# A change to a kernel

A Trainium2 kernel in raw Bass. Each change is traced through the code before it is run; then its result is given, and at the end why.

## The inputs

From the reference program:

~~~python
D_MODEL = 2048
BATCH = 1
SEQ = 256
DEPTH = 1
DEC_BATCH = 8
DEC_SEQ = 1
PAST_LEN = 2048
PAGE_SIZE = 128
N_MEM = 256
CHUNK = 128
GMLP_GROUPS = 6
GMLP_GROUP_DIM = 128
GMLP_WIDTH = GMLP_GROUPS * GMLP_GROUP_DIM
POOL_WINDOWS = (2, 4, 8, 16)
POOL_GROUPS = len(POOL_WINDOWS)
POOL_GROUP_DIM = 192
POOL_WIDTH = POOL_GROUPS * POOL_GROUP_DIM
POOL_STATE = max(POOL_WINDOWS) - 1
XA_HEADS = 4
XA_HEAD_DIM = 128
XA_WIDTH = XA_HEADS * XA_HEAD_DIM
N_BRANCHES = 3
IN_WIDTH = 2 * GMLP_WIDTH + POOL_WIDTH + XA_WIDTH + N_BRANCHES * D_MODEL
SPLITS = (GMLP_WIDTH, 2 * GMLP_WIDTH, 2 * GMLP_WIDTH + POOL_WIDTH,
          2 * GMLP_WIDTH + POOL_WIDTH + XA_WIDTH)
N_EXPERT_GROUPS = 4
EXPERTS_PER_GROUP = 8
N_EXPERTS = N_EXPERT_GROUPS * EXPERTS_PER_GROUP
TOP_K = 2
D_EXPERT = 512
EPS = 1e-6
kernel_name = "hybrid_gmlp_pool_memxattn_hmoe_step"
_drawn_inputs = setup_inputs
def setup_inputs(seed: int = 0) -> dict:
    key = jax.random.key(seed)
    ks = iter(jax.random.split(key, 48))
    f32 = jnp.float32
    def nrm(shape, scale):
        return jax.random.normal(next(ks), shape, f32) * scale
    def gain(shape):
        return 1.0 + 0.05 * jax.random.normal(next(ks), shape, f32)
    G, E = N_EXPERT_GROUPS, EXPERTS_PER_GROUP
    return {
        "x_prompt": nrm((BATCH, SEQ, D_MODEL), 1.0),
        "x_sample": nrm((DEC_BATCH, DEC_SEQ, D_MODEL), 1.0),
        "mem_prompt": nrm((BATCH, N_MEM, D_MODEL), 1.0),
        "cache_mem_k": nrm((DEPTH, DEC_BATCH, N_MEM, XA_HEADS, XA_HEAD_DIM), 1.0),
        "cache_mem_v": nrm((DEPTH, DEC_BATCH, N_MEM, XA_HEADS, XA_HEAD_DIM), 1.0),
        "state_pool": nrm((DEPTH, DEC_BATCH, POOL_STATE, POOL_WIDTH), 1.0),
        "g_mix": gain((DEPTH, D_MODEL)),
        "w_in": nrm((DEPTH, D_MODEL, IN_WIDTH), D_MODEL ** -0.5),
        "ln_v_g": gain((DEPTH, GMLP_WIDTH)),
        "ln_v_b": nrm((DEPTH, GMLP_WIDTH), 0.02),
        "w_s": nrm((DEPTH, GMLP_GROUPS, CHUNK, CHUNK), CHUNK ** -0.5),
        "b_s": gain((DEPTH, GMLP_GROUPS, CHUNK)),
        "w_pool": nrm((DEPTH, POOL_GROUPS, POOL_GROUP_DIM, POOL_GROUP_DIM), POOL_GROUP_DIM ** -0.5),
        "pool_scale": gain((DEPTH, POOL_WIDTH)),
        "g_mem": gain((DEPTH, D_MODEL)),
        "w_mkv": nrm((DEPTH, D_MODEL, 2 * XA_WIDTH), D_MODEL ** -0.5),
        "w_br_a": nrm((DEPTH, GMLP_WIDTH, D_MODEL), GMLP_WIDTH ** -0.5),
        "w_br_b": nrm((DEPTH, POOL_WIDTH, D_MODEL), POOL_WIDTH ** -0.5),
        "w_br_c": nrm((DEPTH, XA_WIDTH, D_MODEL), XA_WIDTH ** -0.5),
        "w_o": nrm((DEPTH, D_MODEL, D_MODEL), D_MODEL ** -0.5),
        "g_ffn": gain((DEPTH, D_MODEL)),
        "w_rg": nrm((DEPTH, D_MODEL, G), D_MODEL ** -0.5),
        "b_rg": nrm((DEPTH, G), 0.01),
        "w_re": nrm((DEPTH, G, D_MODEL, E), D_MODEL ** -0.5),
        "b_re": nrm((DEPTH, G, E), 0.01),
        "w_gate": nrm((DEPTH, G, E, D_MODEL, D_EXPERT), D_MODEL ** -0.5),
        "w_up": nrm((DEPTH, G, E, D_MODEL, D_EXPERT), D_MODEL ** -0.5),
        "w_down": nrm((DEPTH, G, E, D_EXPERT, D_MODEL), D_EXPERT ** -0.5),
        "g_final": gain((D_MODEL,)),
    }
def setup_inputs(seed=0):
    import zlib
    import numpy as np
    out = dict(_drawn_inputs(seed))
    spreads = {}
    factors = {'ln_v_b': 2.935, 'b_re': 8.39}
    for name, (base, spread) in spreads.items():
        noise = np.random.default_rng([zlib.crc32(name.encode()), seed]).standard_normal(out[name].shape)
        drawn = base * np.exp(spread * noise) if base else spread * noise
        out[name] = __import__('jax').numpy.asarray(drawn.astype(out[name].dtype))
    for name, factor in factors.items():
        out[name] = (out[name] * factor).astype(out[name].dtype)
    return out
~~~

## The kernel

This version passes the check below. Parts that the changes do not touch are left out, as marked.

~~~python
import concourse.bass as bass
from concourse import mybir
from contextlib import ExitStack
F32 = mybir.dt.float32
F32R = mybir.dt.float32r
I32 = mybir.dt.int32
ALU = mybir.AluOpType
ACT = mybir.ActivationFunctionType
AX = mybir.AxisListType
P = 128
D = 2048
KT = D // P
TP, TS = 256, 8
T = TP + TS
TILES = ((0, P), (P, P), (TP, TS))
# ... lines 16 to 31 left out
CHUNK = 4096
CC = CHUNK // KT
FAR = 10000.0
N_MKV, N_Z, N_GRP = 8, 22, 8
# ... lines 36 to 40 left out
Z_V, Z_Q, Z_P, Z_U, Z_G = 8, 14, 18, 24, 30
Z_O = Z_G + 6 * N_GRP
Z_END = Z_O + 16
# ... lines 44 to 78 left out
S0 = 32
ACC = ((0, P, 0, P), (0, P, P, P), (S0, S0 + TS, TP - S0, S0 + TS))
# ... lines 81 to 84 left out
def branch_kernel(nc, io, outs):
# ... lines 86 to 89 left out
    with ctx:
# ... lines 91 to 96 left out
        x_all = sb("x_all", 3 * D)
        trunk = sb("trunk", 3 * KT * T)
        side = sb("side", 17424)
        ident = sb("ident", P)
        small = sb("small", 304)
        npass_i = sb("npass_i", 1, I32)
        bank = [ctx.enter_context(nc.psum_tensor(f"bank{i}", [P, 512], F32)) for i in range(8)]
# ... lines 104 to 113 left out
        x = view(x_all, 0, 3, D)
# ... lines 115 to 117 left out
        x_rows = view(trunk, 0, 2, D)
        mem_rows = view(trunk, 2 * KT * T, 2, D)
        mem_squares = view(trunk, KT * T + 2 * BW, D)
# ... lines 121 to 125 left out
        xs_rows, squares = view(side, 0, D), view(side, D, D)
# ... lines 127 to 154 left out
        TW = TS * 33
        ppad = view(side, at, 2 * NH, TW)
        ppad_diag = view(side, at, 2 * NH, TS, 33)[:, :, :, 0]
# ... lines 158 to 162 left out
        qpad_diag = view(side, at, NH, TS, 33)[:, :, :, 0]
        qpad_flat = view(side, at, NH * TW)
        at += NH * TW
        ext = side[:, at:at + 768].rearrange("p (k b t) -> p k b t", k=GG, b=TS)
# ... lines 167 to 176 left out
        TRUNK0 = 4 * CHUNK + P + 3 * D
# ... lines 178 to 251 left out
        acc2 = view(trunk, CHUNK, 2, D)
        gfin = view(trunk, CHUNK + 2 * D, D)
        xgT = view(trunk, CHUNK + 3 * D, KT, P)
        P01 = trunk[:, CHUNK + 3 * D + KT * P:].rearrange("p (t e c) -> p t e c", t=3, e=EPR)
        P01f = view(trunk, CHUNK + 3 * D + KT * P, 3, P)
        hrow = x_all.rearrange("p (t j c) -> p t j c", t=3, j=KT)
        def acc(t, c0, c1):
            return acc2[:, t, c0:c1] if t < 2 else x[S0:S0 + TS, 2, c0:c1]
# ... lines 260 to 268 left out
        rm, rx, rh = view(small, 68, 2), view(small, 70, 3), view(small, 73, 3)
# ... lines 270 to 273 left out
        dg = view(small, 88, GG, TS)
        rc = view(small, 136, 4, 16)
        wsum = view(small, 200, TS)
# ... lines 277 to 287 left out
        z_ready, z_done = sem("z_ready"), sem("z_done")
# ... lines 289 to 299 left out
        sq_blk, h_var, h_sqrt, hsq_ready, rows_last, wr_ok = (
            sem("sq_blk"), sem("h_var"), sem("h_sqrt"), sem("hsq_ready"), sem("rows_last"), sem("wr_ok"))
# ... lines 302 to 313 left out
        half_full, acc2_in = sem("half_full"), sem("acc2_in")
# ... lines 315 to 329 left out
        def _(sp):
# ... lines 331 to 346 left out
            sp.dma_start(xs_rows[0:TS, :], x_sample[:, 0, :]).then_inc(x_in[1], 16)
# ... lines 348 to 418 left out
            sp.dma_start(gfin, g_final.rearrange("(o n) -> o n", o=1).to_broadcast([P, D])).then_inc(gfin_in, 16)
# ... lines 420 to 444 left out
            sp.dma_start(y_sample[:, 0, :], acc(2, 0, D)).then_inc(y_out, 16)
            sp.wait_ge(y_out, 80)
        @block.gpsimd
        def _(pool):
            nc.gpsimd.memset(ident[:, :], 0.0).then_inc(pool_chain, 1)
            pool.wait_ge(pool_chain, 1)
            nc.gpsimd.affine_select(out=ident[:, :], in_=ident[:, :], compare_op=ALU.not_equal, fill=1.0, base=0,
# ... lines 452 to 459 left out
            with nc.allow_non_contiguous_dma(reason="a few hundred words of per-channel constants"):
                pool.dma_start(pscale, pool_scale[0].rearrange("(k p) -> p k", p=P)).then_inc(const_in, 16)
                pool.dma_start(w00[0:TS, :], w_s_cols[0:1, :, 0].to_broadcast([TS, GG])).then_inc(const_in, 16)
# ... lines 463 to 469 left out
            pool.wait_ge(z_done, Z_V)
# ... lines 471 to 477 left out
            pool.wait_ge(z_done, Z_U)
# ... lines 479 to 482 left out
            pool.dma_start(new_gv[0, :, 0, :], vN[0:TS, 2, :]).then_inc(gv_out, 16)
# ... lines 484 to 521 left out
            pool.dma_start(x[S0:S0 + TS, 2, :], x[0:TS, 2, :]).then_inc(acc2_in, 16)
        @block.scalar
        def _(act):
# ... lines 525 to 547 left out
            def take_kv(n):
                next_hi(n)
                dst = kT[:, n, :] if n < NH else vC[:, n - NH, :]
                nc.scalar.activation(dst, take_z(n)[:, 0:NM], ACT.Copy).then_inc(z_done, 1)
# ... lines 552 to 577 left out
            row_sums(xs_rows[0:TS, :], TS, 4)
            nc.scalar.activation(rx, ssx, ACT.Sqrt, scale=1.0 / D, bias=eps_col).then_inc(x_sqrt, 1)
# ... lines 580 to 589 left out
            def row_squares(k):
                act.wait_ge(aux_ready, A_O + k + 1)
                ps = bank[2 + (A_O + k + TURN) % AUX]
                for t, (_, n) in enumerate(TILES):
                    nc.scalar.activation(sq_rows[0:n, t, :], ps[0:n, t * P:(t + 1) * P], ACT.Square, scale=D ** -0.5,
# ... lines 595 to 616 left out
            def take_v(n):
                next_hi(n)
                nc.scalar.activation(vT[:, n - Z_V, :], take_z(n)[:, 0:T], ACT.Gelu).then_inc(z_done, 1)
            def take_q(n):
                next_hi(n)
                nc.scalar.activation(qT[:, n - Z_Q, :], take_z(n)[:, 0:T], ACT.Copy).then_inc(z_done, 1)
            def take_p(n):
                next_hi(n)
                nc.scalar.activation(pT[:, n - Z_P, PAD:PAD + T], take_z(n)[:, 0:T], ACT.Copy).then_inc(z_done, 1)
            def take_u(n):
# ... lines 627 to 630 left out
                nc.scalar.activation(u_tmp[:, k % 3, :], take_z(n)[:, 0:T], ACT.Gelu).then_inc(z_done, 1)
# ... lines 632 to 638 left out
            nc.scalar.activation(rm, ssm, ACT.Sqrt, scale=1.0 / D, bias=eps_col).then_inc(mem_sqrt, 1)
# ... lines 640 to 663 left out
            def gate_unit(g, u):
# ... lines 665 to 668 left out
                if u < 6:
                    nc.scalar.activation(sg[:, u % 2, u // 2, :], bank[u % 2][:, 0:T], ACT.Sigmoid).then_inc(z_done, 1)
# ... lines 671 to 686 left out
            for k in range(KT):
                if k + 2 < KT:
                    split_hi(k % 2, raw_count(N_OUT + k + 2), (z_ready, Z_O + k + 1))
# ... lines 690 to 692 left out
            nc.scalar.activation(rh, ssh, ACT.Sqrt, bias=eps_col).then_inc(h_sqrt, 1)
# ... lines 694 to 696 left out
            nc.scalar.activation(x[0:TS, 2, D - P:D], ps[0:TS, 2 * P:3 * P], ACT.Copy)
            nc.scalar.activation(x[:, 0:2, D - P:D], ps[:, 0:2 * P].rearrange("p (t c) -> p t c", t=2),
# ... lines 699 to 708 left out
            with act.Fori(0, npass) as k:
                with act.Fori(0, ROUNDS) as r:
# ... lines 711 to 713 left out
                    for n in range(4):
# ... lines 715 to 720 left out
                        for t, (p0, p1, _, _) in enumerate(ACC):
# ... lines 722 to 726 left out
                            nc.scalar.activation(y[p0:p1, 3, :], acc(t, n * 512, (n + 1) * 512), ACT.Square,
                                                 scale=D ** -0.5, accum_out=ssh4[p0:p1, t, n:n + 1]).then_inc(sq_done, 1)
            act.wait_ge(f_var, 1)
            for t, (p0, p1, _, _) in enumerate(ACC):
                act.wait_ge(fin_ready, t + 1)
                nc.scalar.activation(y[p0:p1, t, :], bank[2 + t][p0:p1, :], ACT.Square, scale=D ** -0.5,
# ... lines 733 to 739 left out
            nc.scalar.activation(acc(2, 0, 1536), acc(2, 0, 1536), ACT.Copy, scale=rx[S0:S0 + TS, 2:3]).then_inc(ya_final, 1)
        @block.vector
        def _(dve):
# ... lines 743 to 754 left out
            V.memset(one_d, 1.0 / D).then_inc(pad_ok, 1)
# ... lines 756 to 770 left out
            def root_diag(root, i0, i1):
                link(V.reciprocal(r_all[:, i0:i1], r_all[:, i0:i1]))
                dve.wait_ge(id_ok, 1)
                for i in range(i0, i1):
                    V.tensor_scalar(diag[:, i, :], ident[:, :], r_all[:, i:i + 1], None, ALU.mult).then_inc(dg0_ready, 1)
# ... lines 776 to 818 left out
            V.tensor_tensor(dg[0:TS], ident[0:TS, 0:TS].unsqueeze(1).to_broadcast([TS, GG, TS]),
                            w00[0:TS, :].unsqueeze(2).to_broadcast([TS, GG, TS]), ALU.mult).then_inc(dg_ready, 1)
# ... lines 821 to 826 left out
            dve.wait_ge(z_done, NH)
# ... lines 828 to 834 left out
            for t, (_, n) in enumerate(TILES):
# ... lines 836 to 839 left out
            dve.wait_ge(z_done, Z_P)
            V.tensor_copy(qpad_diag, qT[:, :, TP:T]).then_inc(qp_ready, 1)
            link(V.memset(small[:, 82:88], 1.0))
            def ln_stats(t):
                n = TILES[t][1]
# ... lines 845 to 851 left out
            def ln_apply(t):
                n = TILES[t][1]
# ... lines 854 to 881 left out
            def per_token(ps, n):
                return ps[:, 0:n * 32].rearrange("p (h b) -> p h b", h=n)[:, :, 0:TS]
            def u_mult(k):
                dve.wait_ge(z_done, Z_U + k + 1)
# ... lines 886 to 943 left out
            dve.wait_ge(z_done, Z_U)
# ... lines 945 to 959 left out
            V.tensor_tensor(brT[:, 0:GG, TP:T], ps[:, 0:GG * TS].rearrange("p (g t) -> p g t", g=GG),
                            bs[:, :, 0:1].to_broadcast([P, GG, TS]), ALU.add).then_inc(aux_done, 1)
# ... lines 962 to 985 left out
            def merge(g, b):
                split_lo(N_Z + 8 + b, g)
                dve.wait_ge(z_done, g * 6 + (Z_G + 5 + b))
# ... lines 989 to 1012 left out
            def take_rows(k):
                ps = take(A_O + k)
                dve.wait_ge(sq_blk, 3 * (k + 1))
                cols = slice(k * P, (k + 1) * P)
                V.tensor_copy(x[0:TS, 2, cols], ps[0:TS, 2 * P:3 * P])
                V.tensor_copy(x[:, 0:2, cols], ps[:, 0:2 * P].rearrange("p (t c) -> p t c", t=2)).then_inc(aux_done, 1)
            dve.wait_ge(x_zero, 1)
            for k in range(KT):
                dve.wait_ge(xcol_in[k // 2 % 2], 16 * (k // 4 + 1))
                dve.wait_ge(z_ready, Z_O + k + 1)
                V.tensor_tensor(hcol[:, k % HRING, :], hcol[:, k % HRING, :], bank[k % 2][:, 0:T], ALU.add).then_inc(z_done, 1)
                if k == KT - 1:
                    dve.wait_ge(z_done, Z_O + KT)
                    V.tensor_tensor(h_squares, hcol[:, k % HRING, :], hcol[:, k % HRING, :], ALU.mult).then_inc(hsq_ready, 1)
                if k + 2 < KT:
                    split_lo(N_OUT + k + 2)
                if k < KT - 1:
                    take_rows(k)
                if k == KT - 2:
                    link(V.tensor_reduce(ss_part, ssk[:, :, 0:KT - 1], AX.X, ALU.add))
            dve.wait_ge(lg_ready, KT + 1)
            V.tensor_tensor(ssh, bank[7][:, 3 * LG:3 * LG + 3], ss_part, ALU.add).then_inc(h_var, 1)
            dve.wait_ge(router_in, 16 * 7)
            dve.wait_ge(tri_ok, 9)
            dve.wait_ge(h_sqrt, 1)
            link(V.reciprocal(rh, rh))
            for t in range(3):
                ins = V.scalar_tensor_tensor(out=lg[:, t, :], in0=bank[7][:, t * LG:(t + 1) * LG], scalar=rh[:, t:t + 1], in1=lgb,
                                             op0=ALU.mult, op1=ALU.add)
            link(ins)
            def over(a, n):
                return a.unsqueeze(2).to_broadcast([P, 3, n])
            def first_max(vals, n, m, eq, key, km, hot):
                link(V.tensor_reduce(m, vals, AX.X, ALU.max))
                link(V.tensor_tensor(eq, vals, over(m, n), ALU.is_equal))
                link(V.tensor_tensor(key, eq, rev[:, 0:n].unsqueeze(1).to_broadcast([P, 3, n]), ALU.mult))
                link(V.tensor_reduce(km, key, AX.X, ALU.max))
                link(V.tensor_tensor(hot, key, over(km, n), ALU.is_equal))
            gl = lg[:, :, 0:NG]
            gmax, km, gsum, m1, m2, dm, den, w1, w2 = r1[0], r1[1], r1[2], r1[3], r1[4], r1[5], r1[6], r1[7], r1[8]
            ohg = r4[1]
            first_max(gl, NG, gmax, r4[0], r4[2], km, ohg)
            V.tensor_tensor(r4[0], gl, over(gmax, NG), ALU.subtract).then_inc(lg_exp_in, 1)
            link(V.tensor_tensor(t32, lg[:, :, NG:36].rearrange("p t (g e) -> p t g e", g=NG),
                                 ohg.unsqueeze(3).to_broadcast([P, 3, NG, NE]), ALU.mult))
            esel, oh1, oh2, rank, e2, t8 = r8
            link(V.tensor_reduce(esel, t32.rearrange("p t g e -> p t e g"), AX.X, ALU.add))
            link(V.tensor_tensor(beats, esel.unsqueeze(2).to_broadcast([P, 3, NE, NE]),
                                 esel.unsqueeze(3).to_broadcast([P, 3, NE, NE]), ALU.is_ge))
            link(V.tensor_tensor(beats, beats, before_me.unsqueeze(1).to_broadcast([P, 3, NE, NE]), ALU.mult))
            link(V.tensor_tensor(duel, beats, beats.rearrange("p t i j -> p t j i"), ALU.subtract))
            link(V.tensor_reduce(rank, duel, AX.X, ALU.add))
            link(V.tensor_tensor(t8, rank, cut2.unsqueeze(1).to_broadcast([P, 3, NE]), ALU.is_lt))
            for p1, t0, t1 in ((P, 0, 2), (TS, 2, 3)):
                n = t1 - t0
                hot = ohg[0:p1, t0:t1].unsqueeze(3).to_broadcast([p1, n, NG, NE])
                V.tensor_tensor(sel[0:p1, t0:t1], hot, t8[0:p1, t0:t1].unsqueeze(2).to_broadcast([p1, n, NG, NE]),
                                ALU.mult).then_inc(sel_ready, 1)
            dve.wait_ge(sel_ready, 2)
            link(V.tensor_scalar(far, self_, -FAR, FAR, ALU.mult, ALU.add))
            link(V.tensor_tensor(oh1, rank, cut1.unsqueeze(1).to_broadcast([P, 3, NE]), ALU.is_lt))
            link(V.tensor_tensor(oh2, t8, oh1, ALU.subtract))
            link(V.tensor_tensor(e2, oh1, esel, ALU.mult))
            link(V.tensor_reduce(m1, e2, AX.X, ALU.add))
            link(V.tensor_tensor(e2, oh2, esel, ALU.mult))
            dve.wait_ge(rows_last, 1)
            dve.nop().then_inc(aux_done, 1)
            ps = take(A_POS)
            link(V.tensor_tensor(pos[:, :, 0:NX], far, ps[:, 0:96].rearrange("p (t x) -> p t x", t=3), ALU.add))
            def slot_hot(e0, count):
                V.tensor_tensor(P01, pos[:, :, e0].unsqueeze(3).to_broadcast([P, 3, EPR, CAP]),
                                cidx.unsqueeze(1).unsqueeze(1).to_broadcast([P, 3, EPR, CAP]), ALU.is_equal).then_inc(p_step, 1)
                dve.wait_ge(p_step, count)
            def slot_weights(e0):
                V.tensor_tensor(Pw, P01, combx[:, :, e0].unsqueeze(3).to_broadcast([P, 3, EPR, CAP]), ALU.mult).then_inc(p_ready, 1)
            slot_hot(slice(0, EPR), 1)
            link(V.tensor_reduce(m2, e2, AX.X, ALU.add))
            V.tensor_tensor(dm, m2, m1, ALU.subtract).then_inc(lg_exp_in, 1)
            link(V.tensor_reduce(npf[:, 0:1], ps[:, 96:128], AX.X, ALU.max))
            link(V.tensor_scalar(thr2, thr, npf[:, 0:1], None, ALU.is_lt))
            V.tensor_reduce(npf[:, 1:2], thr2, AX.X, ALU.add).then_inc(aux_done, 1)
            dve.wait_ge(aux_done, A_POS + 1)
# ... lines 1095 to 1101 stand in the diff
            take_gather(0, 0, 0)
            dve.wait_ge(lg_exp, 2)
            link(V.tensor_reduce(gsum, r4[0], AX.X, ALU.add))
            link(V.tensor_scalar(den, dm, 1.0, None, ALU.add))
            link(V.tensor_tensor(den, den, gsum, ALU.mult))
            link(V.reciprocal(w1, den))
            link(V.tensor_tensor(w2, w1, dm, ALU.mult))
            link(V.tensor_tensor(e2, oh2, over(w2, NE), ALU.mult))
            link(V.tensor_tensor(esel, oh1, over(w1, NE), ALU.mult))
            link(V.tensor_tensor(esel, esel, e2, ALU.add))
            for p1, t0, t1 in ((P, 0, 2), (TS, 2, 3)):
                n = t1 - t0
                hot = ohg[0:p1, t0:t1].unsqueeze(3).to_broadcast([p1, n, NG, NE])
                V.tensor_tensor(comb[0:p1, t0:t1], hot, esel[0:p1, t0:t1].unsqueeze(2).to_broadcast([p1, n, NG, NE]),
                                ALU.mult).then_inc(sel_ready, 1)
            dve.wait_ge(sel_ready, 4)
            slot_weights(slice(0, EPR))
            V.memset(y[:, 3, :], 0.0).then_inc(y_zero, 1)
            link(V.tensor_scalar(pos[:, :, NX:NX + EPR], pos[:, :, 0:EPR], -float(CAP), None, ALU.add))
            link(V.tensor_copy(combx[:, :, NX:NX + EPR], combx[:, :, 0:EPR]))
            dve.wait_ge(np_ready, 1)
            npass = dve.value_load(npass_i[0:1, 0:1], min_val=1, max_val=9)
            with dve.Fori(0, npass) as k:
                with dve.Fori(0, ROUNDS) as r:
                    it = k * ROUNDS + r
                    def add(n, job):
                        for t, (p0, p1, _, _) in enumerate(ACC):
                            dve.wait_ge(aux_ready, it * JPR + (A_E + job + t + 1))
                            xv = acc(t, n * 512, (n + 1) * 512)
                            V.tensor_tensor(xv, xv, bank[7 - (job + t) % 2][p0:p1, :], ALU.add).then_inc(aux_done, 1)
                    for q in range(1, 8):
                        take_gather(q, it * JPR, q)
                    dve.wait_ge(acc_ready, 2)
                    dve.wait_ge(acc2_in, 16)
                    for t, (p0, p1, _, _) in enumerate(ACC):
                        dve.wait_ge(aux_ready, it * JPR + (A_E + JOB_LATE + t + 1))
                        V.tensor_copy(acc(t, 3 * 512, D), bank[2 + t][p0:p1, :]).then_inc(aux_done, 1)
                    dve.wait_ge(aux_ready, it * JPR + (A_E + JOB_PW + 1))
                    V.tensor_copy(PwT, bank[7 - JOB_PW % 2][:, 0:T]).then_inc(aux_done, 1)
                    slot_hot(bass.ds(r * EPR + EPR, EPR), k * (ROUNDS + 1) + (r + 2))
                    slot_weights(bass.ds(r * EPR + EPR, EPR))
                    dve.wait_ge(silu_done, it + 1)
                    dve.wait_ge(e_used, it * CPR + (CREDIT + 16))
                    V.scalar_tensor_tensor(out=h.rearrange("s j p -> s (j p)"), in0=bank[1][:, :], scalar=slot_rms, in1=hs,
                                           op0=ALU.mult, op1=ALU.mult).then_inc(h_ready, 1)
                    dve.wait_ge(aux_ready, it * JPR + (A_E + JOB_H + 1))
                    V.tensor_copy(hT.rearrange("p j s -> p (j s)"), bank[7 - JOB_H % 2][:, :]).then_inc(aux_done, 1)
                    take_gather(0, it * JPR, JOB_NEXT)
                    dve.wait_ge(sq_done, it * 9 + 1)
                    add(0, JOB_S[0])
                    add(1, JOB_S[1])
                    add(2, JOB_S[2])
                V.tensor_scalar(cidx, cidx, float(CAP), None, ALU.add).then_inc(p_step, 1)
                dve.wait_ge(p_step, k * (ROUNDS + 1) + (ROUNDS + 2))
            dve.wait_ge(sq_done, npass * (9 * ROUNDS) + 1)
            link(V.tensor_reduce(ss_most, ssh4[:, :, 0:3], AX.X, ALU.add))
            V.tensor_scalar(ss_most, ss_most, EPS, None, ALU.add).then_inc(f_var, 1)
            dve.wait_ge(gfin_in, 16)
            for t, (p0, p1, _, _) in enumerate(ACC):
                link(V.tensor_tensor(acc(t, 0, 1536), acc(t, 0, 1536), gfin[p0:p1, 0:1536], ALU.mult))
            def root(t):
                p0, p1, _, _ = ACC[t]
                dve.wait_ge(f_sqrt, t + 1)
                V.reciprocal(rx[p0:p1, t:t + 1], rx[p0:p1, t:t + 1]).then_inc(f_rms, 1)
                dve.wait_ge(f_rms, t + 1)
            def scale(t, c0, c1):
                return V.tensor_scalar(acc(t, c0, c1), acc(t, c0, c1), rx[:, t:t + 1], None, ALU.mult)
            def scale_last(t):
                p0, p1, _, _ = ACC[t]
                return V.scalar_tensor_tensor(out=acc(t, 1536, D), in0=bank[2 + t][p0:p1, :], scalar=rx[p0:p1, t:t + 1],
                                              in1=gfin[p0:p1, 1536:D], op0=ALU.mult, op1=ALU.mult)
            root(0)
            scale(0, 0, 1024).then_inc(y_final, 1)
            scale(0, 1024, 1536)
            scale_last(0).then_inc(y_final, 1)
            root(1)
            scale(1, 0, 1024).then_inc(y_final, 1)
            scale_last(1).then_inc(y_final, 1)
            root(2)
            scale_last(2).then_inc(y_final, 1)
        @block.tensor
        def _(pe):
            mm, tr = nc.tensor.matmul, nc.tensor.transpose
# ... lines 1185 to 1188 left out
            def z(n):
                if n >= 2:
                    pe.wait_ge(z_done, n - 1)
                return bank[n % 2]
            pe.wait_ge(id_ok, 1)
            def three_products(ps, b, x_hi, x_lo, k0, k1, lo, rows=None):
                for j in range(k0, k1):
# ... lines 1196 to 1200 left out
                    mm(ps[:, 0:n], w_hi[b][:, j, :], x_hi[:, j, :], start=j == k0, stop=False)
                    mm(ps[:, 0:n], w_hi[b][:, j, :], x_lo[:, j, :], start=False, stop=False)
                    ins = mm(ps[:, 0:n], w_lo[b][:, j, :], x_hi[:, j, :], start=False, stop=j == k1 - 1)
# ... lines 1204 to 1215 left out
            def spread(base, parts):
                ps = aux(base)
                for i, c0, n in parts:
                    ins = mm(ps[:, c0:c0 + n], ones_0[0:n, :], diag[0:n, i, 0:n], start=True, stop=True)
                ins.then_inc(aux_ready, 1)
            def scores(hd):
                ps = aux(A_SC[hd])
                for t in range(2):
                    ins = mm(ps[:, t * NM:(t + 1) * NM], qT[:, hd, t * P:(t + 1) * P], kT[:, hd, :], start=True, stop=True)
                ins.then_inc(aux_ready, 1)
            def probs_turn(hd):
# ... lines 1227 to 1229 left out
                for m in range(2):
                    for t in range(2):
                        ins = tr(bank[7][:, m * NM + t * P:m * NM + (t + 1) * P], Pp[hd % 2][t][:, m * P:(m + 1) * P],
                                 ident[:, :])
                ins.then_inc(ht_ready, 1)
            def head(hd):
                ps = aux(A_HO[hd])
                pe.wait_ge(ht_done, hd + 1)
                for m in range(2):
                    ins = mm(ps[:, 0:TP], kvV[:, m, hd * P:(hd + 1) * P], PpT[hd % 2][m], start=m == 0, stop=m == 1)
                ins.then_inc(aux_ready, 1)
            def sample_scores(ps, b0, b1):
                for b in range(b0, b1):
                    pe.wait_ge(cache_in[b % 6], 16 * (b // 6 + 1))
                    for hd in range(NH):
                        ins = mm(ps[32 * hd:32 * hd + 32, 0:NM], qpad[:, hd, 32 * b:32 * b + 32], kbuf[b % 6][:, hd, :],
                                 start=b == 0, stop=b == TS - 1)
                return ins
            VALUE_COUNT = (32, 32, 32, 32, 48, 48, 48, 48)
            def sample_values(ps, b0, b1):
                for b in range(b0, b1):
                    pe.wait_ge(cache_in[(b + 2) % 6], VALUE_COUNT[b])
                    for m in range(2):
                        for hd in range(NH):
                            ins = mm(ps[32 * hd:32 * hd + 32, 0:P], ppad[:, m * NH + hd, 32 * b:32 * b + 32],
                                     vbuf[(b + 2) % 6][:, m, hd * P:(hd + 1) * P], start=b + m == 0, stop=b + m == TS)
# ... lines 1256 to 1260 left out
            spread(A_R, ((2, 0, P), (3, P, P), (4, TP, TS)))
# ... lines 1262 to 1268 left out
            for t in range(2):
                ps = aux(A_VR + t)
                for hd in range(NH):
                    ins = tr(ps[:, hd * P:(hd + 1) * P], vC[:, hd, t * P:(t + 1) * P], ident[:, :])
                ins.then_inc(aux_ready, 1)
            for t, (t0, cnt) in enumerate(TILES):
                for i in range(2):
                    ps, n = aux(A_VN + 2 * t + i), 4 - 2 * i
                    for g in range(n):
                        ins = tr(ps[0:cnt, g * P:(g + 1) * P], vT[:, 4 * i + g, t0:t0 + cnt], ident[:, :])
                    ins.then_inc(aux_ready, 1)
            blk(10)
            pe.wait_ge(z_done, Z_P)
# ... lines 1282 to 1288 left out
            sample_scores(ss, 6, TS).then_inc(aux_ready, 1)
# ... lines 1290 to 1296 left out
            for m in range(2):
                ins = tr(ps[:, m * P:(m + 1) * P], Ps[:, m * P:(m + 1) * P], ident[:, :])
# ... lines 1299 to 1308 left out
            sample_values(so, 6, TS).then_inc(aux_ready, 1)
# ... lines 1310 to 1312 left out
            probs_turn(3)
            ps = aux(A_OT)
            pe.wait_ge(aux_done, A_SO + 1)
            tr(ps[:, 0:P], so_sb, ident[:, :]).then_inc(aux_ready, 1)
            blk(17)
            head(3)
            pe.wait_ge(ln_done, 1)
            pe.wait_ge(wsT_ok, 1)
            for t in range(2):
                for i in range(2):
                    ps, n = aux(A_MX + 2 * t + i), 4 - 2 * i
                    for g in range(n):
                        ins = mm(ps[:, g * P:(g + 1) * P], vN[:, t, (4 * i + g) * P:(4 * i + g + 1) * P], wsT[:, 4 * i + g, :],
                                 start=True, stop=True)
                    ins.then_inc(aux_ready, 1)
            ps = aux(A_MX + 4)
            pe.wait_ge(dg_ready, 1)
            for g in range(GG):
                ins = mm(ps[:, g * TS:(g + 1) * TS], vN[0:TS, 2, g * P:(g + 1) * P], dg[0:TS, g, :], start=True, stop=True)
            ins.then_inc(aux_ready, 1)
            for n in range(18, N_Z):
                blk(n)
            def pooled():
                pe.wait_ge(diff_ready, 1)
                pe.wait_ge(pool_in, 16)
                i = 0
                for k, ks in enumerate(POOL_IN):
                    ps = aux(A_PL + k)
                    for kb in ks:
                        ins = mm(ps[:, 0:T], wp[:, i, :], diff[:, kb, :], start=kb == ks[0], stop=kb == ks[-1])
                        i += 1
                    ins.then_inc(aux_ready, 1)
            def gates(g, u):
                pe.wait_ge(z_done, g * 6 + (Z_G + u - 1))
                three_products(bank[u % 2], u % 2, xn_hi, xn_lo, 0, KT, lo_after(N_Z + u, g)).then_inc(z_ready, 1)
            def branches(g):
                pe.wait_ge(br_split, 3)
                for b in range(2):
                    pe.wait_ge(merged, g * 2 + (b + 1))
                    for i, (k0, k1) in enumerate(((0, 6), (6, 12), (12, 16))):
                        ins = three_products(bank[2 + 3 * b + i], b, br_hi, br_lo, k0, k1,
                                             lo_after(N_Z + 6 + b, g))
                    ins.then_inc(br_ready, 1)
            gates(0, 0)
            pooled()
            for u in range(1, 6):
                gates(0, u)
            branches(0)
            with pe.Fori(1, N_GRP) as g:
                for u in range(6):
                    gates(g, u)
                branches(g)
            pe.wait_ge(merged, 2 * N_GRP)
            def out_rows(k):
                ps = aux(A_O + k)
                pe.wait_ge(z_done, Z_O + k + 1)
                for t, (t0, cnt) in enumerate(TILES):
                    ins = tr(ps[0:cnt, t * P:(t + 1) * P], hcol[:, k % HRING, t0:t0 + cnt], ident[:, :])
                ins.then_inc(aux_ready, 1)
            def logits(k):
                pe.wait_ge(z_done, Z_O + k + 1)
                for t, (t0, cnt) in enumerate(TILES):
                    ins = mm(bank[7][0:cnt, t * LG:(t + 1) * LG], hcol[:, k % HRING, t0:t0 + cnt], wr[:, k, :], start=False,
                             stop=False)
                ins.then_inc(lg_ready, 1)
            def beside(k):
                def rows(j):
                    if k == 0 and j >= KT - 2:
                        pe.wait_ge(merged, 2 * N_GRP + j + 3 - KT)
                    if k == 1 and j == 4:
                        pe.wait_ge(tri_ok, 2)
                        mm(bank[7][:, 0:4 * NX], ident[:, :], sel4, start=True, stop=False)
                    if k and j == 8:
                        out_rows(k - 1)
                    if k and j == 12:
                        logits(k - 1)
                return rows
            pe.wait_ge(wr_ok, 1)
            for c in range(8):
                for b in range(2):
# ... lines 1393 to 1398 stand in the diff
                t0, cnt = TILES[t]
# ... lines 1400 to 1410 stand in the diff
            mm(ps[:, 0:4 * NX], tri, sel4, start=True, stop=False)
            for u in range(3):
# ... lines 1413 to 1433 stand in the diff
            with pe.Fori(0, npass) as k:
                with pe.Fori(0, ROUNDS) as r:
                    it = k * ROUNDS + r
                    def eaux(q):
                        pe.wait_ge(aux_done, it * JPR + (A_E + q - 1))
                        return bank[7 - q % 2]
                    def scatter_late():
                        pe.wait_ge(y_ready, it * 4 + 1)
                        pe.wait_ge(y_zero, 1)
                        for t, (_, _, t0, cnt) in enumerate(ACC):
                            mm(bank[2 + t][0:cnt, :], PwT[:, t0:t0 + cnt], y[:, 3, :], start=False,
                               stop=True).then_inc(aux_ready, 1)
                    def last_columns(t):
                        cnt = ACC[t][3]
                        rows = acc2[:, t, 3 * 512:D] if t < 2 else x[:, 2, 3 * 512:D]
                        mm(bank[2 + t][0:cnt, :], ident[:, 0:cnt], rows, start=True, stop=False)
                    def scatter(n):
                        for t, (_, _, t0, cnt) in enumerate(ACC):
                            ps = eaux(JOB_S[n] + t)
                            if t == 0:
                                pe.wait_ge(y_ready, it * 4 + (n + 2))
                            mm(ps[0:cnt, :], PwT[:, t0:t0 + cnt], y[:, n, :], start=True, stop=True).then_inc(aux_ready, 1)
                    for c in range(CPR):
                        s = EORDER[c % ESLOTS]
                        if c == 1:
                            pe.wait_ge(aux_done, it * JPR + (A_E + 1))
                            gather(1, it * JPR, 1)
                        if 1 <= c < 7:
                            gather(c + 1, it * JPR, c + 1)
                        if c == 7:
                            scatter_late()
                        if c == 8:
                            ps = eaux(JOB_PW)
                            pe.wait_ge(p_ready, it + 1)
                            for t, (t0, cnt) in enumerate(TILES):
                                ins = tr(ps[:, t0:t0 + cnt], Pwf[0:cnt, t, :], ident[0:cnt, 0:cnt])
                            ins.then_inc(aux_ready, 1)
                        if c == 0:
                            pe.wait_ge(aux_done, it * JPR + (A_E + JOB_NEXT + 1 - JPR))
                        elif c < 8:
                            pe.wait_ge(aux_done, it * JPR + (A_E + c + 1))
                        if c == 17:
                            pe.wait_ge(p_step, k * (ROUNDS + 1) + (r + 2))
                            gather(0, it * JPR, JOB_NEXT)
                        if c in (18, 20, 22):
                            scatter((c - 18) // 2)
                        if c == 19:
                            pe.wait_ge(aux_done, it * JPR + (A_E + JOB_LATE + 3))
                            last_columns(0)
                        if c == 21:
                            last_columns(1)
                        if c == 16:
                            ps = eaux(JOB_H)
                            pe.wait_ge(h_ready, it + 1)
                            for j in range(4):
                                ins = tr(ps[:, j * P:(j + 1) * P], h[:, j, :], ident[:, :])
                            ins.then_inc(aux_ready, 1)
                            pe.wait_ge(aux_done, it * JPR + (A_E + JOB_H + 1))
                        pe.wait_ge(full[s], it * expert_full(CPR - ESLOTS + c % ESLOTS) + expert_full(c))
                        w = e_slot[s].rearrange("p (j e n) -> p j e n", e=EPR, j=2)
                        for jj in range(2):
                            if jj and c == CPR - 1:
                                last_columns(2)
                                pe.wait_ge(half_full, it * 16 + 16)
                            for e in range(EPR):
                                sl = slice(e * CAP, (e + 1) * CAP)
                                if c < 16:
                                    j = 2 * (c % 8) + jj
                                    ins = mm(bank[c // 8][sl, :], xgT[:, j, sl], w[:, jj, e, :], start=j == 0, stop=j == KT - 1)
                                else:
                                    n, j = (c - 16) // 2, 2 * (c % 2) + jj
                                    ins = mm(bank[2 + n][sl, :], hT[:, j, sl], w[:, jj, e, :],
                                             start=j == 0, stop=j == 3)
                        ins.then_inc(e_used, 1)
            pe.wait_ge(y_ready, npass * (4 * ROUNDS) + 1)
            for t, (_, _, t0, cnt) in enumerate(ACC):
                mm(bank[2 + t][0:cnt, :], PwT[:, t0:t0 + cnt], y[:, 3, :], start=False, stop=True).then_inc(fin_ready, 1)
_INS = ["x_prompt", "x_sample", "x_cols", "mem_prompt", "mem_cols", "k_cols", "cache_mem_v", "state_cols", "gain_cols",
        "dense_units", "ln_v_g", "ln_v_b", "w_s_cols", "b_s", "pool_blocks", "pool_scale", "w_rg", "b_rg", "w_re", "b_re",
        "expert_chunks", "g_final"]
# ... lines 1514 to 1525 left out
def columns(*rows):
    import numpy as np
    x = np.concatenate([np.asarray(r).reshape(-1, D) for r in rows])
    return np.ascontiguousarray(x.reshape(-1, KT, P).transpose(2, 1, 0))
def pack_units(w_mkv, w_in, w_br_a, w_br_b, w_br_c, w_o):
# ... lines 1531 to 1541 left out
    for g in range(N_GRP):
        for u in range(8):
            c0 = g * CC + u % 2 * P
            put(N_MKV + N_Z + 8 * g + u, branches[:, c0:c0 + P] if u >= 6 else
                win[:, GATE_COL + u // 2 * D + c0:GATE_COL + u // 2 * D + c0 + P])
# ... lines 1547 to 1549 left out
def key_columns(cache_k):
    import numpy as np
    k = np.asarray(cache_k)[0].reshape(TS, P, 2, NH, DH)
    return np.ascontiguousarray(k.transpose(0, 4, 3, 2, 1).reshape(TS, DH, NH, NM))
def state_columns(state):
    import numpy as np
    out = np.zeros((P, GG, TS, PAD), np.float32)
    out[..., :NST] = np.asarray(state)[0].reshape(TS, NST, GG, P).transpose(3, 2, 0, 1)
    return out.reshape(P, GG * TS * PAD)
# ... lines 1559 to 1565 left out
def kernel(**inputs):
# ... lines 1567 to 1570 left out
    arrays, ins, outs = {}, [], []
# ... lines 1572 to 1591 left out
    res[5] = res[5].reshape(P, GG, TS, PAD)[..., 1:].transpose(2, 3, 1, 0).reshape(1, TS, NST, BW)
    return tuple(res)
~~~

## The check

Each version is built for the chip and then run in the instruction-level simulator with its race detector on. The run must end, and the outputs must be finite and agree with the reference within bounds. A version can fail by a data race, a semaphore race, a deadlock, NaN or inf, wrong values, a read of memory that it has not written, or a refusal by the build. The simulator fills memory that was never written with NaN and refuses most reads of bytes that still belong to an earlier tile.

## Change 1, to the kernel above

~~~diff
--- before.py
+++ after.py
@@ -1095,7 +1095,7 @@
             V.tensor_copy(npass_i[:, :], npf[:, 1:2]).then_inc(np_ready, 1)
             def take_gather(q, base, job):
                 dve.wait_ge(aux_ready, base + (A_E + job + 1))
-                if q == 0:
+                if q == 1:
                     V.tensor_copy(slot_rms, bank[7 - job % 2][:, 2 * P:2 * P + 1])
                 V.tensor_tensor(xgT[:, 2 * q:2 * q + 2, :], bank[7 - job % 2][:, 0:2 * P].rearrange("p (j t) -> p j t", j=2),
                                 gffnr[:, 2 * q:2 * q + 2].unsqueeze(2).to_broadcast([P, 2, P]), ALU.mult).then_inc(aux_done, 1)
@@ -1393,6 +1393,11 @@
                     k = 2 * c + b
                     three_products(z(Z_O + k), b, mg_hi, mg_lo, 0, KT, lo_after(N_OUT + k),
                                    beside(k)).then_inc(z_ready, 1)
+            def stay_busy(n):
+                for _ in range(n):
+                    mm(bank[0][:, 0:P], ident[:, :], ident[:, :], start=True, stop=True)
+            pe.wait_ge(z_done, Z_O + KT - 1)
+            stay_busy(2)
             logits(KT - 1)
             pe.wait_ge(hsq_ready, 1)
             for t in (2, 0, 1):
@@ -1400,11 +1405,13 @@
                 ins = mm(bank[7][0:cnt, 3 * LG + t:3 * LG + t + 1], h_squares[:, t0:t0 + cnt], one_d, start=False, stop=t == 1)
             ins.then_inc(lg_ready, 1)
             out_rows(KT - 1)
+            stay_busy(3)
             pe.wait_ge(rows_last, 1)
             for t in range(2):
                 if t == 0:
                     pe.wait_ge(aux_done, A_O + KT - 1)
                 mm(bank[2 + t][:, :], ident[:, :], x[:, t, 3 * 512:D], start=True, stop=False)
+            stay_busy(5)
             pe.wait_ge(sel_ready, 2)
             pe.wait_ge(tri_ok, 9)
             ps = aux(A_POS)
@@ -1413,21 +1420,24 @@
                 ins = mm(ps[:, (u + 1) * NX:4 * NX].rearrange("p (t x) -> p t x", x=NX), ones,
                          self_[:, u, :].unsqueeze(1).to_broadcast([P, 3 - u, NX]), start=False, stop=u == 2)
             ins.then_inc(aux_ready, 1)
-            pe.wait_ge(acc2_in, 16)
-            mm(bank[4][0:S0 + TS, :], ident[:, 0:S0 + TS], x[:, 2, 3 * 512:D], start=True, stop=False)
+            stay_busy(4)
             def gather(q, base, job):
                 pe.wait_ge(aux_done, base + (A_E + job - 1))
                 ps = bank[7 - job % 2]
                 for jj in range(2):
                     for t in range(3):
-                        ins = mm(ps[:, jj * P:(jj + 1) * P], hrow[:, t, 2 * q + jj, :], P01f[:, t, :],
+                        n = TILES[t][1]
+                        ins = mm(ps[:, jj * P:(jj + 1) * P], hrow[0:n, t, 2 * q + jj, :], P01f[0:n, t, :],
                                  start=t == 0, stop=t == 2)
-                if q == 0:
+                if q == 1:
                     for t in range(3):
-                        ins = mm(ps[:, 2 * P:2 * P + 1], P01f[:, t, :], rh[:, t:t + 1], start=t == 0, stop=t == 2)
+                        n = TILES[t][1]
+                        ins = mm(ps[:, 2 * P:2 * P + 1], P01f[0:n, t, :], rh[0:n, t:t + 1], start=t == 0, stop=t == 2)
                 ins.then_inc(aux_ready, 1)
             pe.wait_ge(p_step, 1)
             gather(0, 0, 0)
+            pe.wait_ge(acc2_in, 16)
+            mm(bank[4][0:S0 + TS, :], ident[:, 0:S0 + TS], x[:, 2, 3 * 512:D], start=True, stop=False)
             pe.wait_ge(np_ready, 1)
             npass = pe.value_load(npass_i[0:1, 0:1], min_val=1, max_val=9)
             pe.wait_ge(aux_done, A_E + 1)
~~~

### Trace

1. The hunks in order.
   - `take_gather`: the copy of `bank[7 - job % 2][:, 256:257]` into `slot_rms` moves from q == 0 to q == 1.
   - A new PE helper `stay_busy(n)` writes `bank[0][:, 0:P]` from `ident`. A new wait `z_done >= Z_O + KT - 1` precedes `stay_busy(2)`.
   - `stay_busy(3)` follows `out_rows(KT - 1)`, `stay_busy(5)` follows the seeds of banks 2 and 3, and `stay_busy(4)` follows the A_POS product.
   - `acc2_in >= 16` and the bank 4 seed move below `gather(0, 0, 0)`.
   - `gather` reads only `hrow[0:n]`, `P01f[0:n]` and `rh[0:n]`, with n = 128, 128, 8. Its `rh` product moves to q == 1.

2. Is bank 0 free at the first `stay_busy`? `Z_G + 6 * N_GRP` gives Z_O = 30 + 48 = 78. `z(78 + k)` returns `bank[k % 2]`, so k = 14 is the last writer of bank 0 and k = 15 uses bank 1. DVE reads `bank[k % 2]` in the hcol add and increments `z_done`. The k = 14 add brings it to 78 + 15 = 93. The new wait is for Z_O + 15 = 93, exactly that read's completion. The k = 15 add reads bank 1 and may overlap safely.

3. Can that wait hang? The k = 14 add needs `z_ready` 93, which PE has already issued before the new wait. `logits(15)` then waits for 94 anyway. No cycle appears.

4. Does any engine use bank 0 during the later bursts? The printed aux formula is `bank[2 + (...) % AUX]`, so it never names bank 0. Logits and the square sums are in bank 7, and the seeds are in banks 2 to 4. The next writer is the expert product `bank[c // 8][sl, :]` at c = 0, on PE, with start at j == 0. The Trainium skill (PSUM) says matmuls complete in program order and a starting matmul overwrites, so leftovers in columns 0:128 vanish. The start clears bits in bank 0 alone, leaving the open group in bank 7 intact.

5. Are the operands legal? `ident` is a written F32 [128, 128] SBUF tile, ready since `id_ok`. The output has 128 fp32 columns, within one bank. There is no NaN source.

6. Does `slot_rms` have a value before its first reader? Round 0: DVE runs `take_gather(0, 0, 0)` without the copy, then `take_gather(1, 0, 1)` waits for `aux_ready` A_E + 2. PE issues `gather(1, 0, 1)` at c == 1, and job 1 gives bank 6 on both sides, column 256. The copy precedes the multiply that raises `aux_done` to A_E + 2. PE at c = 1 waits for `aux_done` A_E + 2 before that chunk's products, so chunk 7 and the completed bank 0 come after the copy. DVE's own reader, `scalar=slot_rms`, follows `silu_done` and `e_used` at CREDIT + 16, both downstream. ACT's silu lines are left out; a reader that consumes the completed bank 0 is ordered as well.

7. Does the later copy overwrite a value still needed? The copy of round it + 1 comes at q = 1, after DVE has waited for `silu_done` it + 1 and issued the h product. The h product increments `h_ready`, PE waits for it at c == 16 and signs `aux_ready`, and DVE waits for that before going on. Both reads are closed.

8. Is the selection in `P01` that of the same round at job 1? Middle round: `slot_hot` for the next round comes after `take_gather(7)`, and `gather(0, ..., JOB_NEXT)` uses the new P01. The next trip's gathers 1 to 7 still use that P01. At the last round of a pass, `ds(r * EPR + EPR, EPR)` reaches the extra columns at NX, whose positions carry minus CAP, so the first round of pass k + 1 gets its own P01 too. `rh` at small columns 73:76 was also read throughout the loop before. The value in `slot_rms` therefore matches xgT.

9. Is bank 6 free for job 1's extra column? PE waits for `it * JPR + (A_E + 1)` before `gather(1)`, which covers every earlier aux job, the prior round's included. The start at column 256 clears bits only after the two column blocks have stopped. Their data remains.

10. Does cutting tile 2 to eight rows change the sum? The sample tile has tokens only in rows 0:8. DVE's product writes `sel` only for `TS` rows there, and `far` serves to push unselected rows away; the dropped rows should have matched no slot. x rows 32:40 hold the accumulator and were never tokens. The contraction starts at partition 0 with 8 rows for all operands, which is legal; `dg[0:TS]` is used likewise. Mixed row counts in one bank raise the row-tile warning of the Trainium skill (PSUM): different row tiles must not write one bank at once. Here the 128-row tiles and the 8-row tile both include row group 0, so they are not disjoint tiles running side by side.

11. Does `gather(0)` race with the DMA `x[S0:S0 + TS, 2, :]` now that the wait is later? The DMA writes rows 32:40 and reads rows 0:8. The new gather reads rows 0:8 of tile 2: read against read. Tiles 0 and 1 are other columns. The row cut is what makes the moved wait safe. The bank 4 seed reads `x[:, 2, 1536:2048]` over all rows, and the `acc2_in` wait still stands immediately before it.

12. Was the earlier `acc2_in` wait protecting something else? DVE has its own `dve.wait_ge(acc2_in, 16)` before touching acc(2). ACT's squares of acc(2) follow DVE's adds. The conditions before the DMA are left out, but it had to complete before any gather earlier, so it cannot depend on `gather(0)`; no deadlock.

13. Is bank 4 still free at its seed, and seeded before use? It moved later on the same queue; `gather(0)` writes bank 7 only. A_POS's aux bank cannot be bank 4, since the old seed already overwrote bank 4 before DVE had to read A_POS. The first accumulation there is `scatter_late` at c == 7, well after the seed. Bank 7 for `gather(0)` keeps its wait on `aux_done` A_E - 1.

14. Weighing: the riskiest access is `gather(0)` beside the pool DMA into x rows 32:40, closed by `hrow[0:n, ...]` with n = 8. Next is `slot_rms` at q == 1, closed by PE's wait for A_E + c + 1 at c = 1. Bank 0 is closed by the count 93. The remaining doubt lies in left-out ACT lines. The forecast is a pass.

Verdict before the run: it passes the check (chance of passing: 90 in 100).

### Result

The version passed the check. It also gave the right result on a Trainium2 chip.

## Why change 1 passed

A near version failed with a data race:

~~~text
RaceCondition: Single-core race (core 0)
READ(x_all) without proper synchronization with prior op WRITE(x_all) that updates acc2_in to 16, but this READ only waited on acc2_in >= 0. The prior op is SDMA packets on SWDGE queue 0 (qPoolDynamic) engines 0,1,2,3,4,5,6,7 (#21 on engine 0).
Prior Instruction I-745 :  PL DMACopy wait:S[rows_last]>=1 out=[dt.float32@x_all_set+200704:[[6144, 8], [1, 2048]]] in=[dt.float32@x_all_set+4096:[[6144, 8], [1, 2048]]] queue=qPoolDynamic mode=Copy oob_is_err=True cce_op=AluOpType.bypass single_packet=False ant_dge_precooked=False  update:S[acc2_in]+=16
[cut]
~~~

From that version to this one:

~~~diff
--- before.py
+++ after.py
@@ -1427,9 +1427,11 @@
                 for jj in range(2):
                     for t in range(3):
-                        ins = mm(ps[:, jj * P:(jj + 1) * P], hrow[:, t, 2 * q + jj, :], P01f[:, t, :],
+                        n = TILES[t][1]
+                        ins = mm(ps[:, jj * P:(jj + 1) * P], hrow[0:n, t, 2 * q + jj, :], P01f[0:n, t, :],
                                  start=t == 0, stop=t == 2)
                 if q == 1:
                     for t in range(3):
-                        ins = mm(ps[:, 2 * P:2 * P + 1], P01f[:, t, :], rh[:, t:t + 1], start=t == 0, stop=t == 2)
+                        n = TILES[t][1]
+                        ins = mm(ps[:, 2 * P:2 * P + 1], P01f[0:n, t, :], rh[0:n, t:t + 1], start=t == 0, stop=t == 2)
                 ins.then_inc(aux_ready, 1)
             pe.wait_ge(p_step, 1)
~~~

The riskiest place is the pool copy `pool.dma_start(x[S0:S0 + TS, 2, :], x[0:TS, 2, :])`, which writes rows 32:40 of tile 2. The change puts `gather(0, 0, 0)` ahead of PE's `acc2_in` wait, so the copy may still be running. The line that keeps this right is `hrow[0:n, t, 2 * q + jj, :]` with `n = TILES[t][1]`. For tile 2 it reads rows 0:8, which the copy only reads. The bank 4 seed does read rows 32:40, but `pe.wait_ge(acc2_in, 16)` still stands before it.

The near version had the full `hrow[:, t, ...]`. Its message names I-745, whose output offset 200704 equals 32 * 6144 + 4096, which is row 32, tile 2, with 8 rows of 2048. The message reports a read that waited only on `acc2_in >= 0`. The part printed does not name the reader. Of the operands that differ only `hrow` lies in `x_all`, and only `gather(0, 0, 0)` runs before the wait, so it is that gather's tile 2 matmul. The only lines that differ are the row cuts in `gather`, and they remove the race.

The rule comes from the message and the code: a later read that overlaps a DMA's output has to be ordered after that DMA's completion (here by the `acc2_in` wait), or have a footprint that excludes it. What the near version would compute on a chip was not run.

The other risks close by counts: `z_done` 93 frees bank 0, and A_E + 2 at `c == 1` orders the `slot_rms` copy before bank 0 completes.

The trace in hindsight. The forecast was right. Step 11 decided it: it set the moved wait against the pool DMA and found the row cut that separates them, which the near version's race confirms. Step 12 rested on left-out conditions before the DMA; the message shows `rows_last >= 1` there. Step 6 left ACT's silu lines open, step 10 guessed that dropped rows match no slot, and step 13 inferred the aux bank of A_POS from the earlier order. The simulator pass finds no race or wrong value from these, and the chip run gave the right result.

To carry over. When a wait for a DMA is moved below a matmul, compare the exact partitions and columns each matmul operand reads with those the DMA writes, including rows that carry no useful data.
